# A change to a kernel

A Trainium2 kernel in Tile for eight cores. Each change is traced through the code before it is run; then its result is given, and at the end why.

## The inputs

From the reference program:

~~~python
D_MODEL = 1024
BATCH = 1
SEQ = 2048
DEPTH = 1
HEAD_DIM = 64
FOX_HEADS = 8
DIFF_HEADS = 4
FOX_WIDTH = FOX_HEADS * HEAD_DIM
DIFF_WIDTH = DIFF_HEADS * 2 * HEAD_DIM
MIX_WIDTH = FOX_WIDTH + DIFF_WIDTH
IN_WIDTH = 3 * FOX_WIDTH + FOX_HEADS + 3 * DIFF_WIDTH
D_FF = ((8 * D_MODEL // 3 + 255) // 256) * 256
BLOCK_Q = 128
EPS = 1e-6
kernel_name = "fox_diffattn_hybrid_adaln"
_drawn_inputs = setup_float32
def setup_float32(seed: int = 0) -> dict:
    key = jax.random.key(0)
    ks = jax.random.split(key, 20)
    f32 = jnp.float32
    nrm = lambda k, shape, s: jax.random.normal(k, shape, f32) * s
    d = D_MODEL
    return {
        "x": nrm(ks[0], (BATCH, SEQ, d), 1.0),
        "c": nrm(ks[1], (BATCH, d), 1.0),
        "ln1_g": 1.0 + nrm(ks[2], (DEPTH, d), 0.02),
        "ln2_g": 1.0 + nrm(ks[3], (DEPTH, d), 0.02),
        "w_ada": nrm(ks[4], (DEPTH, d, 6 * d), 0.5 * d ** -0.5),
        "b_ada": nrm(ks[5], (DEPTH, 6 * d), 0.02),
        "w_in": nrm(ks[6], (DEPTH, d, IN_WIDTH), d ** -0.5),
        "b_f": 1.5 + nrm(ks[7], (DEPTH, FOX_HEADS), 0.1),
        "fox_qk_g": 1.0 + nrm(ks[8], (DEPTH, 2, HEAD_DIM), 0.02),
        "diff_qk_g": 1.0 + nrm(ks[9], (DEPTH, 2, HEAD_DIM), 0.02),
        "diff_lam": nrm(ks[10], (DEPTH, 4, HEAD_DIM), 0.1),
        "diff_norm_g": 1.0 + nrm(ks[11], (DEPTH, 2 * HEAD_DIM), 0.02),
        "w_out": nrm(ks[12], (DEPTH, MIX_WIDTH, d), MIX_WIDTH ** -0.5),
        "w_gate": nrm(ks[13], (DEPTH, d, D_FF), d ** -0.5),
        "w_up": nrm(ks[14], (DEPTH, d, D_FF), d ** -0.5),
        "w_down": nrm(ks[15], (DEPTH, D_FF, d), D_FF ** -0.5),
    }
def setup_float32(seed=0):
    import zlib
    import numpy as np
    out = dict(_drawn_inputs(seed))
    spreads = {}
    factors = {'ln1_g': 8.0,
     'ln2_g': 8.0,
     'b_f': 8.0,
     'fox_qk_g': 8.0,
     'diff_qk_g': 8.0,
     'diff_lam': 3.723,
     'diff_norm_g': 26.131}
    for name, (base, spread) in spreads.items():
        noise = np.random.default_rng([zlib.crc32(name.encode()), seed]).standard_normal(out[name].shape)
        drawn = base * np.exp(spread * noise) if base else spread * noise
        out[name] = __import__('jax').numpy.asarray(drawn.astype(out[name].dtype))
    for name, factor in factors.items():
        out[name] = (out[name] * factor).astype(out[name].dtype)
    return out
def setup_inputs():
    return {k: jnp.asarray(v).astype(jnp.bfloat16) for k, v in setup_float32(0).items()}
~~~

## The kernel

This version passes the check below.

~~~python
import numpy as np
import concourse.bass as bass
import concourse.tile as tile
from concourse import mybir
AF = mybir.ActivationFunctionType
ALU = mybir.AluOpType
AX = mybir.AxisListType
BF = mybir.dt.bfloat16
FH = mybir.dt.float16
F32 = mybir.dt.float32
PSUM = bass.MemoryType.PSUM
ALL = [list(range(8))]
D = 1024
S = 2048
NF = 22
EPS = 1e-6
SC = 64.0
NEG = -1.0e30
def input_shard_spec():
    return {}
def kernel(tc, ins, outs):
    nc = tc.nc
    out = outs[0]
    pid = nc.sync.partition_id()
    slopes = np.array([2.0 ** (-2.0 * (r // 2 + 1)) for r in range(8)])
    pidx = np.arange(128)
    tab = np.zeros((8, 128, 18), np.float32)
    for r in range(8):
        for t in range(16):
            tab[r, :, t] = slopes[r] / SC * (128 * t + pidx)
        tab[r, :, 16] = 1.0 if r % 2 == 0 else 0.0
        tab[r, :, 17] = 0.0 if r % 2 == 0 else 1.0
    tabd = nc.inline_tensor(tab, name="percore")
    cst = np.zeros((128, 4, 128), np.float32)
    cst[:, 0] = np.eye(128)
    cst[:, 1] = pidx[:, None] <= pidx[None, :]
    cst[:, 2] = np.where(pidx[:, None] <= pidx[None, :], 0.0, NEG)
    cst[:, 3] = np.where(pidx[None, :] <= pidx[:, None], 0.0, NEG)
    cstd = nc.inline_tensor(cst, name="consts")
    with (
        tc.tile_pool(name="perm", bufs=1) as perm,
        tc.tile_pool(name="psum", bufs=1, space=PSUM) as pp,
        tc.tile_pool(name="dram", bufs=1, space=bass.MemoryType.DRAM) as dram,
    ):
        csf = perm.tile([128, 2, 128], F32, name="csf")
        idf = csf[:, 0, :]
        trif = csf[:, 1, :]
        idb = perm.tile([128, 128], BF, name="idb")
        idh = perm.tile([128, 128], FH, name="idh")
        onesf = perm.tile([128, 128], F32, name="onesf")
        onesb = perm.tile([128, 128], BF, name="onesb")
        pc = perm.tile([128, 18], F32, name="pc")
        nc.vector.memset(onesf[:], 1.0)
        nc.vector.memset(onesb[:], 1.0)
        gate = perm.tile([128, 8, 2816], BF, name="gate")
        wout = perm.tile([128, 8, D], BF, name="wout", tag="wo")
        recv = [perm.tile([128, 8, 192], BF, name=f"recv{g}") for g in range(2)]
        xown = perm.tile([128, 2, D], BF, name="xown")
        x2 = perm.tile([128, 2, D], F32, name="x2")
        g1b = perm.tile([128, D], BF, name="g1b")
        g2b = perm.tile([128, D], BF, name="g2b")
        mod48 = perm.tile([128, 48], F32, name="mod48")
        r16 = perm.tile([128, 16], F32, name="r16")
        a1 = perm.tile([128, 8], F32, name="a1")
        a2 = perm.tile([128, 8], F32, name="a2")
        vecT = perm.tile([128, 65], F32, name="vecT")
        small = perm.tile([128, 64], F32, name="small")
        modrow = perm.tile([4, 128], F32, name="modrow")
        modrow2 = perm.tile([4, 128], F32, name="modrow2")
        gdn = perm.tile([128, 1], F32, name="gdn")
        mhalf = perm.tile([128, 1], F32, name="mhalf")
        nc.vector.memset(mhalf[:], -0.5)
        epsc = perm.tile([128, 1], F32, name="epsc")
        nc.vector.memset(epsc[:], EPS)
        def rstd_ln(dst, ssq, n):
            nc.scalar.activation(dst, ssq, AF.Ln, bias=epsc[:], scale=1.0 / n)
            nc.scalar.activation(dst, dst, AF.Exp, scale=-0.5)
        def rstd_of(dst, ssq, n):
            nc.gpsimd.tensor_scalar(dst, ssq, 1.0 / n, EPS, ALU.mult, ALU.add)
            nc.gpsimd.tensor_tensor(dst, dst, mhalf[:, 0:1].to_broadcast(list(dst.shape)) if len(dst.shape) == 2 else mhalf[:, 0:1].unsqueeze(2).to_broadcast(list(dst.shape)), ALU.pow)
        nc.scalar.preload_act_table_set("natural_log_exp_and_others")
        attp = tc.tile_pool(name="attp", bufs=1)
        att = attp.__enter__()
        earlyp = tc.tile_pool(name="early", bufs=1, side="right")
        early = earlyp.__enter__()
        x0 = ins["x"][0]
        vecc = early.tile([8, 128], BF, name="vecc")
        vec = early.tile([128, 128], BF, name="vec")
        modrecv = early.tile([4, 8, 128], F32, name="modrecv", tag="u", bufs=2)
        modrecv2 = att.tile([4, 8, 128], F32, name="modrecv2")
        cmask = att.tile([128, 512], BF, name="cmask")
        maskT = att.tile([128, 128], BF, name="maskT")
        nc.scalar.dma_start(csf[:], cstd[:, 0:2, :])
        nc.scalar.dma_start(vecc[:], ins["c"][0].rearrange("(a b) -> a b", b=128))
        wada = early.tile([128, 8, 256], BF, name="wada", tag="xT2")
        wsrc = ins["w_ada"][0].rearrange("(k p) n -> p k n", p=128)
        nc.sync.dma_start(wada[:], wsrc[:, :, bass.ds(pid * 256, 256)])
        xst = early.tile([128, 2, D], BF, name="xst", tag="xT1")
        nc.sync.dma_start(xst[:], x0[bass.ds(pid * 256, 256), :].rearrange("(q p) d -> p q d", p=128))
        nc.scalar.dma_start(vec[0:8, :], ins["ln1_g"][0].rearrange("(a b) -> a b", b=128))
        nc.scalar.dma_start(vec[16:64, :], ins["b_ada"][0].rearrange("(a b) -> a b", b=128))
        nc.scalar.dma_start(vec[8:16, :], ins["ln2_g"][0].rearrange("(a b) -> a b", b=128))
        nc.scalar.dma_start(vec[64:65, :], ins["diff_norm_g"][0].unsqueeze(0))
        xn = []
        def loadx(t):
            xt = early.tile([128, D], BF, name=f"xn{t}", tag="xn", bufs=4)
            nc.sync.dma_start(xt[:], x0[128 * t:128 * t + 128, :])
            xn.append(xt)
        for t in range(4):
            loadx(t)
        wraw = early.tile([128, 8, 449], BF, name="wraw")
        w0 = ins["w_in"][0].rearrange("(k p) n -> p k n", p=128)
        for dst, n, off in ((0, 64, pid * 64), (64, 64, pid * 64 + 512), (128, 64, pid * 64 + 1544),
                            (192, 64, pid * 64 + 2056), (256, 1, pid + 1536), (257, 64, pid * 64 + 1024),
                            (321, 128, (pid // 2) * 128 + 2568)):
            nc.sync.dma_start(wraw[:, :, dst:dst + n], w0[:, :, bass.ds(off, n)], allow_slow_non_contiguous=True)
        bfb = early.tile([128, 1], BF, name="bfb")
        nc.sync.dma_start(bfb[:], ins["b_f"][:, bass.ds(pid, 1)].to_broadcast([128, 1]), allow_slow_non_contiguous=True)
        nc.sync.dma_start(pc[:], tabd[bass.ds(pid, 1), :, :].rearrange("a p c -> (a p) c"))
        gqt = early.tile([4, 64], BF, name="gqt")
        nc.sync.dma_start(gqt[0:2, :], ins["fox_qk_g"][0])
        nc.sync.dma_start(gqt[2:4, :], ins["diff_qk_g"][0])
        lamb = early.tile([128, 4, 64], BF, name="lamb")
        nc.sync.dma_start(lamb[:], ins["diff_lam"][:].to_broadcast([128, 4, 64]))
        csl = early.tile([128, 2, 128], F32, name="csl", tag="sq", bufs=2)
        nc.sync.dma_start(csl[:], cstd[:, 2:4, :])
        wadb = early.tile([128, 8, 512], BF, name="wadb", tag="xT3")
        for t in range(4, 16):
            loadx(t)
            if t == 7:
                nc.sync.dma_start(wadb[:], wsrc[:, :, bass.ds(pid * 512 + 2048, 512)])
        nc.vector.tensor_copy(idb[:], idf)
        sel = att.tile([4, 4, 128], BF, name="sel")
        nc.vector.tensor_copy(sel[:], csf[0:4, 0, 0:4].unsqueeze(2).to_broadcast([4, 4, 128]))
        bada4 = att.tile([4, 4, 128], BF, name="bada4")
        for i, off in ((0, 2048), (2, 5120)):
            nc.sync.dma_start(bada4[:, i:i + 2, :], ins["b_ada"][0][off:off + 1024].rearrange("(r j f) -> j r f", r=2, j=4))
        nc.vector.tensor_copy(idh[:], idf)
        flow = []
        def load(dst, src):
            d = nc.sync.dma_start(dst, src)
            if len(flow) >= 2:
                tc.add_manual_dep(d.ins, flow[-2].ins.name,
                                  mybir.DependencyInfo(mybir.DependencyClass.Sync, mybir.DependencyReason.DATA),
                                  reason="at most two weight loads in flight, so that exchanges do not queue behind them")
            flow.append(d)
        xv = x0.rearrange("(g a s p) d -> g a s p d", g=2, a=8, s=8)
        for g in range(2):
            load(xown[:, g, :], xv[g][:, bass.ds(pid, 1), :, :].rearrange("a s p d -> a (s p) d"))
        wosrc = ins["w_out"][0].rearrange("(k p) n -> p k n", p=128)
        for k in range(0, 8, 2):
            load(wout[:, k:k + 2, :], wosrc[:, k:k + 2, :])
        gsrc = ins["w_gate"][0].rearrange("(k p) n -> p k n", p=128)
        for k in range(8):
            load(gate[:, k, :], gsrc[:, k, :])
        xT = {}
        def xtrans(t):
            c, q = divmod(t, 4)
            if q == 0:
                xT[c] = early.tile([128, 8, 512], BF, name=f"xT{c}", tag=f"xT{c}")
            ps = pp.tile([128, 8, 128], BF, name="psx", tag="s2", bufs=2)
            for k in range(8):
                nc.tensor.transpose(ps[:, k, :], xn[t][:, 128 * k:128 * k + 128], idb[:])
            if t >= 4 or t % 2 == 1:
                nc.scalar.copy(xT[c][:, :, 128 * q:128 * q + 128], ps[:])
            else:
                nc.vector.tensor_copy(xT[c][:, :, 128 * q:128 * q + 128], ps[:])
        psc = pp.tile([128, 8], BF, name="psc", tag="tp")
        nc.tensor.transpose(psc[:], vecc[:], idb[0:8, 0:8])
        cT = small[:, 24:32]
        nc.vector.tensor_copy(cT, psc[:])
        nc.vector.tensor_scalar(small[:, 0:8], cT, -1.0, 80.0, ALU.mult, ALU.min)
        nc.scalar.activation(small[:, 0:8], small[:, 0:8], AF.Exp)
        nc.vector.tensor_scalar(small[:, 0:8], small[:, 0:8], 1.0, None, ALU.add)
        nc.vector.reciprocal(small[:, 8:16], small[:, 0:8])
        condh = perm.tile([128, 8], FH, name="condh")
        nc.vector.tensor_tensor(condh[:], cT, small[:, 8:16], ALU.mult)
        for t in range(4):
            xtrans(t)
        psm = pp.tile([128, 8], F32, name="psm", tag="u")
        for j in range(2):
            for k in range(8):
                nc.tensor.matmul(psm[:, j:j + 1], wada[:, k, 128 * j:128 * j + 128], condh[:, k:k + 1],
                                 start=(k == 0), stop=(k == 7))
        junk = early.tile([128, 2, D], BF, name="junk", tag="wp")
        ss = small[:, 16:18]
        nc.vector.tensor_tensor_reduce(junk[:, 0, :], xst[:, 0, :], xst[:, 0, :], 1.0, 0.0, ALU.mult, ALU.add, ss[:, 0:1])
        nc.scalar.activation(junk[:, 1, :], xst[:, 1, :], AF.Square, accum_out=ss[:, 1:2])
        pay = perm.tile([128, 4], F32, name="pay")
        rstd_ln(pay[:, 2:4], ss, D)
        nc.vector.tensor_copy(pay[:, 0:2], psm[:, 0:2])
        psr = pp.tile([4, 128], F32, name="psr", tag="tp")
        nc.tensor.transpose(psr[:], pay[:], idf)
        nc.vector.tensor_copy(modrow[:], psr[:])
        with tc.collective(replica_groups=ALL, shared_outs=[modrecv[:]], sems=1) as cc:
            inc = cc.remote_dma_broadcast_einops(modrecv[:], modrow[:], remote_sem=cc.sems[0], repeat="R p f -> S p R f")
            cc.wait_inc(cc.sems[0], inc, acquire=[modrecv[:]])
        psv = pp.tile([128, 80], BF, name="psv", tag="tp")
        nc.tensor.transpose(psv[:, 0:65], vec[0:65, :], idb[0:65, 0:65])
        nc.vector.tensor_copy(vecT[:], psv[:, 0:65])
        psb = pp.tile([128, 8, 4], F32, name="psb", tag="tp")
        for r in range(8):
            nc.tensor.transpose(psb[:, r, :], modrecv[:, r, :], csf[0:4, 0, 0:4])
        nc.vector.tensor_tensor(mod48[:, 0:16].rearrange("p (r j) -> p r j", j=2), psb[:, :, 0:2],
                                vecT[:, 16:32].rearrange("p (r j) -> p r j", j=2), ALU.add)
        nc.vector.tensor_copy(r16[:].rearrange("p (r j) -> p r j", j=2), psb[:, :, 2:4])
        nc.vector.scalar_tensor_tensor(a1[:], mod48[:, 8:16], 1.0, vecT[:, 0:8], ALU.add, ALU.mult)
        wp = early.tile([128, 8, 449], FH, name="wp", tag="wp")
        for k in range(8):
            nc.vector.tensor_scalar(wp[:, k, :], wraw[:, k, :], a1[:, k:k + 1], None, ALU.mult)
        shb = early.tile([128, 8, 128], FH, name="shb")
        nc.vector.tensor_copy(shb[:], mod48[:, 0:8].unsqueeze(2).to_broadcast([128, 8, 128]))
        bbc = early.tile([128, 449], F32, name="bbc")
        def bias():
            psbias = pp.tile([128, 449], F32, name="psbias", tag="tp")
            for k in range(8):
                nc.tensor.matmul(psbias[:], shb[:, k, :], wraw[:, k, :], start=(k == 0), stop=(k == 7))
            nc.vector.tensor_copy(bbc[:], psbias[:])
            nc.vector.tensor_tensor(bbc[:, 256:257], bbc[:, 256:257], bfb[:], ALU.add)
        psg = pp.tile([64, 4], BF, name="psg", tag="tp")
        nc.tensor.transpose(psg[:], gqt[:], idb[0:4, 0:4])
        gk = perm.tile([128, 2], F32, name="gk")
        gt4 = perm.tile([64, 4], F32, name="gt4")
        nc.vector.tensor_copy(gt4[:], psg[:])
        nc.vector.memset(gk[:], 1.0)
        for i in range(2):
            nc.vector.scalar_tensor_tensor(gk[0:64, i:i + 1], gt4[:, 2 * i:2 * i + 1], 0.125,
                                           gt4[:, 2 * i + 1:2 * i + 2], ALU.mult, ALU.mult)
        lprod = early.tile([128, 2, 64], F32, name="lprod")
        lsum = early.tile([128, 2], F32, name="lsum")
        sj = perm.tile([128, 1], F32, name="sj")
        lv = lamb[:].rearrange("p (a b) f -> p a b f", b=2)
        nc.vector.tensor_tensor(lprod[:], lv[:, :, 0, :], lv[:, :, 1, :], ALU.mult)
        nc.vector.tensor_reduce(lsum[:], lprod[:], axis=AX.X, op=ALU.add)
        nc.scalar.activation(lsum[:], lsum[:], AF.Exp)
        nc.vector.tensor_tensor(sj[:], lsum[:, 1:2], lsum[:, 0:1], ALU.subtract)
        nc.vector.tensor_scalar(sj[:], sj[:], -0.2, None, ALU.add)
        nc.vector.scalar_tensor_tensor(sj[:], sj[:], pc[:, 17:18], pc[:, 16:17], ALU.mult, ALU.add)
        nc.vector.memset(cmask[:, 0:384], 0.0)
        nc.vector.tensor_copy(cmask[:, 384:512], csl[:, 1, :])
        nc.vector.tensor_copy(maskT[:], csl[:, 0, :])
        V = att.tile([128, 16, 194], BF, name="V")
        nc.gpsimd.memset(V[:, :, 0:1], 1.0)
        nc.gpsimd.memset(V[:, :, 193:194], 1.0)
        stg = [early.tile([128, 4, 4, 128], FH, name=f"stg{i}") for i in range(2)]
        mst = [att.tile([128, 4, 128], FH, name=f"mst{i}") for i in range(2)]
        for i in range(2):
            nc.gpsimd.memset(stg[i][:, :, :, 64:128], 0.0)
            nc.gpsimd.memset(stg[i][:, :, 0, 64:66], SC)
            nc.gpsimd.memset(stg[i][:, :, 2, 64:65], SC)
            nc.gpsimd.memset(stg[i][:, :, 1, 96:97], SC)
            nc.gpsimd.memset(stg[i][:, :, 3, 96:97], SC)
            nc.gpsimd.memset(mst[i][:], 0.0)
        Q, K = [], []
        for c in range(4):
            Q.append(att.tile([128, 2, 512], FH, name=f"Q{c}"))
            K.append(att.tile([128, 2, 512], FH, name=f"K{c}"))
        carry = att.tile([128, 5], F32, name="carry")
        nc.vector.memset(carry[:, 0:1], 0.0)
        def inproj(c):
            u = early.tile([128, 4, 257], F32, name="u", tag="u", bufs=2)
            ssq = early.tile([128, 4, 4], F32, name="ssq", tag="ssq", bufs=2)
            for q in range(4):
                t = 4 * c + q
                tg = ("u", "po0", "po1")[t % 3] if c < 3 else ("u", "s2")[t % 2]
                ps = pp.tile([128, 449], F32, name="psu", tag=tg, bufs=(2 if tg in ("s1", "s2") else 1))
                for k in range(8):
                    nc.tensor.matmul(ps[:], xT[c][:, k, 128 * q:128 * q + 128], wp[:, k, :], start=(k == 0), stop=(k == 7))
                    if k % 2 == 1 and k < 7:
                        yield 2 * 449
                if c == 0 and q == 0:
                    bias()
                vt = early.tile([128, 449], F32, name="vt", tag="vt", bufs=2)
                nc.scalar.activation(vt[:], ps[:], AF.Copy, scale=r16[:, t:t + 1])
                nc.gpsimd.tensor_tensor(u[:, q, :], vt[:, 0:257], bbc[:, 0:257], ALU.add)
                nc.gpsimd.tensor_tensor(V[:, t, 1:193], vt[:, 257:449], bbc[:, 257:449], ALU.add)
                sq = early.tile([128, 4, 64], F32, name="sq", tag="sq", bufs=2)
                nc.scalar.activation(sq[:], u[:, q, 0:256].rearrange("p (a b) -> p a b", b=64), AF.Square)
                nc.vector.tensor_reduce(ssq[:, q, :], sq[:], axis=AX.X, op=ALU.add)
                yield 2 * 449
            rs = early.tile([128, 4, 4], F32, name="rs", tag="rs", bufs=2)
            rstd_ln(rs[:], ssq[:], 64)
            az = early.tile([128, 4], F32, name="az", tag="az", bufs=2)
            lf = early.tile([128, 4], F32, name="lf", tag="lf", bufs=2)
            zf = u[:, :, 256]
            nc.vector.scalar_tensor_tensor(az[:], zf, -1.0, zf, ALU.mult, ALU.min)
            nc.scalar.activation(az[:], az[:], AF.Exp)
            nc.scalar.activation(az[:], az[:], AF.Ln, bias=1.0)
            nc.vector.scalar_tensor_tensor(lf[:], zf, 0.0, az[:], ALU.min, ALU.subtract)
            lfs[c] = lf
            nc.gpsimd.tensor_copy(lfp[c][:, 0:1], carry[:, c:c + 1])
            for q in range(4):
                dst = lfp[c][:, q + 1:q + 2] if q < 3 else carry[:, c + 1:c + 2]
                nc.gpsimd.tensor_tensor(dst, lfp[c][:, q:q + 1], lf[:, q:q + 1], ALU.add)
            st = stg[c % 2]
            nc.gpsimd.tensor_copy(st[:, :, 3, 64], pc[:, 4 * c:4 * c + 4])
            for q in range(4):
                eng = nc.gpsimd if q == 0 else nc.vector
                eng.tensor_tensor(st[:, q, :, 0:64], u[:, q, 0:256].rearrange("p (a b) -> p a b", b=64),
                                  rs[:, q, :].unsqueeze(2).to_broadcast([128, 4, 64]), ALU.mult)
        lfs = {}
        lfp = [early.tile([128, 4], F32, name=f"lfp{c}") for c in range(4)]
        def qkt(c):
            st, lf = stg[c % 2], lfs[c]
            pscum = pp.tile([128, 4], F32, name="pscum", tag="tp")
            nc.tensor.matmul(pscum[:], trif, lf[:], start=True, stop=False)
            nc.tensor.matmul(pscum[:], onesf[:], lfp[c][:], start=False, stop=True)
            nc.vector.tensor_scalar(st[:, :, 1, 64], pscum[:], -1.0 / SC, None, ALU.mult)
            nc.vector.scalar_tensor_tensor(st[:, :, 1, 65], pscum[:], -1.0 / SC, st[:, :, 1, 64], ALU.mult, ALU.subtract)
            yield 1024
            for base, dst, tg in ((0, Q, "tp"), (1, K, "s2")):
                ps = pp.tile([128, 2, 512], FH, name="psq", tag=tg, bufs=(1 if tg == "tp" else 2))
                for m in range(2):
                    for q in range(4):
                        nc.tensor.transpose(ps[:, m, 128 * q:128 * q + 128], st[:, q, base + 2 * m, :], idh[:])
                    if dst is K:
                        nc.scalar.activation(K[c][:, m, :], ps[:, m, :], AF.Copy, scale=gk[:, m:m + 1])
                    yield 512
                if dst is Q:
                    nc.vector.tensor_copy(Q[c][:], ps[:])
        def pass1(c):
            pm = att.tile([128, 2, 4, 4], F32, name="pm", tag="pm", bufs=2)
            units = []
            for m in range(2):
                full = [(q, kc) for q in range(4) for kc in range(c)]
                for i in range(4):
                    units += [(m,) + f for f in full[i * c:(i + 1) * c]] + [(m, i, c)]
            nu = 0
            for m, q, kc in units:
                n = 512 if kc < c else 128 * (q + 1)
                tg = ("s1", "s1", "u")[nu % 3] if c == 2 else "s1"
                nu += 1
                ps = pp.tile([128, 512], F32, name="ps1", tag=tg, bufs=(2 if tg == "s1" else 1))
                nc.tensor.matmul(ps[:, 0:n], Q[c][:, m, 128 * q:128 * q + 128], K[kc][:, m, 0:n], start=True, stop=True)
                if kc < c:
                    nc.vector.tensor_reduce(pm[:, m, q, kc:kc + 1], ps[:], axis=AX.X, op=ALU.max)
                else:
                    jk = att.tile([128, 512], BF, name="jk", tag="jk", bufs=1)
                    nc.vector.tensor_tensor_reduce(jk[:, 0:n], ps[:, 0:n], cmask[:, 512 - n:512], 1.0, NEG, ALU.add, ALU.max, pm[:, m, q, kc:kc + 1])
                yield n
            yield 1024
            mx = att.tile([128, 2, 4], F32, name="mx", tag="mx", bufs=2)
            nc.vector.tensor_reduce(mx[:], pm[:, :, :, 0:c + 1], axis=AX.X, op=ALU.max)
            ms = mst[c % 2]
            for m, col in ((0, 96), (1, 32)):
                nc.vector.tensor_scalar(ms[:, :, col], mx[:, m, :], -1.0 / SC, None, ALU.mult)
            yield 1024
            ps = pp.tile([128, 512], FH, name="psmx", tag="tp")
            for q in range(4):
                nc.tensor.transpose(ps[:, 128 * q:128 * q + 128], ms[:, q, :], idh[:])
            nc.vector.tensor_copy(Q[c][96:97, 0, :], ps[96:97, :])
            nc.scalar.copy(Q[c][96:97, 1, :], ps[32:33, :])
            yield 512
        def pass2(c):
            po = [pp.tile([128, 512], F32, name=f"po{i}", tag=f"po{i}") for i in range(2)]
            fox = [po[1][:, 129 + 65 * q:129 + 65 * q + 65] for q in range(4)]
            dif = [po[0][:, 129 * q:129 * q + 129] for q in range(3)] + [po[1][:, 0:129]]
            started = [False, False]
            nk = 4 * c + 4
            def pv(m, kt, q0, pt):
                for q in range(q0, 4):
                    if m == 0:
                        o, b, rhs = fox[q], 1, V[:, kt, 0:65]
                    else:
                        o, b, rhs = dif[q], (0 if q < 3 else 1), V[:, kt, 65:194]
                    nc.tensor.matmul(o, pt[:, 128 * (q - q0):128 * (q - q0) + 128], rhs, start=not started[b],
                                     stop=(kt == 4 * c + q), skip_group_check=True)
                    started[b] = True
                return (4 - q0) * (65 if m == 0 else 129)
            pend = []
            for m in (0, 1):
                for kt in range(nk):
                    q0 = max(0, kt - 4 * c)
                    n = 512 - 128 * q0
                    tg = ("s2", "s2", "tp")[kt % 3] if c >= 1 else "s2"
                    ps = pp.tile([128, 512], F32, name="ps2", tag=tg, bufs=(2 if tg == "s2" else 1))
                    kc, ki = divmod(kt, 4)
                    nc.tensor.matmul(ps[:, 0:n], K[kc][:, m, 128 * ki:128 * ki + 128], Q[c][:, m, 128 * q0:512], start=True, stop=(kt < 4 * c))
                    if kt >= 4 * c:
                        nc.tensor.matmul(ps[:, 0:128], idb[:], maskT[:], start=False, stop=True)
                    pt = att.tile([128, 512], BF, name="pt", tag="pt", bufs=4)
                    nc.scalar.activation(pt[:, 0:n], ps[:, 0:n], AF.Exp)
                    pend.append((m, kt, q0, pt))
                    yield n
                    if len(pend) > 2:
                        yield pv(*pend.pop(0))
            while pend:
                yield pv(*pend.pop(0))
            at = att.tile([128, 4, 192], BF, name="at", tag="at", bufs=2)
            ri = att.tile([128, 8], F32, name="ri", tag="ri", bufs=2)
            fx = po[1][:, 129:389].rearrange("p (q e) -> p q e", e=65)
            d3 = po[0][:, 0:387].rearrange("p (q e) -> p q e", e=129)
            nc.vector.reciprocal(ri[:, 0:4], fx[:, :, 0])
            nc.vector.reciprocal(ri[:, 4:7], d3[:, :, 128])
            nc.vector.reciprocal(ri[:, 7:8], po[1][:, 128:129])
            nc.vector.tensor_scalar(ri[:, 4:8], ri[:, 4:8], sj[:], None, ALU.mult)
            nc.vector.tensor_tensor(at[:, :, 0:64], fx[:, :, 1:65], ri[:, 0:4].unsqueeze(2).to_broadcast([128, 4, 64]), ALU.mult)
            nc.vector.tensor_tensor(at[:, 0:3, 64:192], d3[:, :, 0:128], ri[:, 4:7].unsqueeze(2).to_broadcast([128, 3, 128]), ALU.mult)
            nc.vector.tensor_scalar(at[:, 3, 64:192], po[1][:, 0:128], ri[:, 7:8], None, ALU.mult)
            rv = recv[c // 2][64 * (c % 2):64 * (c % 2) + 64, :, :]
            with tc.collective(replica_groups=ALL, shared_outs=[rv], sems=1) as cc:
                inc = cc.remote_dma_broadcast_einops(rv, at[:], remote_sem=cc.sems[0], rearrange="R (S pl) q c -> S (q pl) R c")
                cc.wait_inc(cc.sems[0], inc, acquire=[rv])
            yield 0
        def xtr(c):
            for t in range(4 * c, 4 * c + 4):
                xtrans(t)
                yield 1024
        def mods2a():
            psm2 = pp.tile([128, 8], F32, name="psm2", tag="tp")
            for j in range(4):
                for k in range(8):
                    nc.tensor.matmul(psm2[:, j:j + 1], wadb[:, k, 128 * j:128 * j + 128], condh[:, k:k + 1],
                                     start=(k == 0), stop=(k == 7))
            pay2 = perm.tile([128, 4], F32, name="pay2")
            nc.vector.tensor_copy(pay2[:], psm2[:, 0:4])
            yield 512
            psr2 = pp.tile([4, 128], F32, name="psr2", tag="tp")
            nc.tensor.transpose(psr2[:], pay2[:], idf)
            nc.vector.tensor_copy(modrow2[:], psr2[:])
            yield 512
        def mods2():
            psb = pp.tile([128, 8, 4], F32, name="psb2", tag="tp")
            for r in range(8):
                nc.tensor.transpose(psb[:, r, :], modrecv2[:, r, :], csf[0:4, 0, 0:4])
            nc.vector.tensor_tensor(mod48[:, 16:48].rearrange("p (r j) -> p r j", j=4), psb[:],
                                    vecT[:, 32:64].rearrange("p (r j) -> p r j", j=4), ALU.add)
            nc.vector.scalar_tensor_tensor(a2[:], mod48[:, 32:40], 1.0, vecT[:, 8:16], ALU.add, ALU.mult)
            nc.vector.tensor_scalar(gdn[:], vecT[:, 64:65], 0.8, None, ALU.mult)
            yield 512
            modb = att.tile([4, 4, 128], BF, name="modb", tag="pt", bufs=4)
            nc.gpsimd.tensor_tensor(modb[:, 0:2, :], modrecv2[:, 0:2, :], bada4[:, 0:2, :], ALU.add)
            nc.gpsimd.tensor_tensor(modb[:, 2:4, :], modrecv2[:, 6:8, :], bada4[:, 2:4, :], ALU.add)
            for dst, base, f in ((g1b, 0, 1.0), (g2b, 2, 0.5)):
                for h in range(2):
                    psd = pp.tile([128, 512], F32, name="psd", tag="u")
                    for j in range(4):
                        nc.tensor.matmul(psd[:, 128 * j:128 * j + 128], sel[:, j, :], modb[:, base + h, :], start=True, stop=True)
                    nc.scalar.activation(dst[:, 512 * h:512 * h + 512], psd[:], AF.Copy, scale=f)
                    yield 512
        def chain(*gs):
            for g in gs:
                yield from g
        T_IN = 4 * 8 * 449
        T_QK = 1024 + 2048
        T_X = 4096
        def tot1(c):
            return 8 * 512 * c + 2 * 1280 + 512 + 2048
        def tot2(c):
            return (8 * c) * 512 + 2 * 1280 + (16 * c + 10) * 194
        def merge(*streams):
            live = [[0, tot, g, a, b] for g, tot, a, b in streams]
            while live:
                s = min(live, key=lambda e: e[3] + (e[4] - e[3]) * e[0] / e[1])
                try:
                    s[0] += next(s[2])
                except StopIteration:
                    live.remove(s)
        late = late2 = latep = late2p = up = down = None
        def exch2():
            with tc.collective(replica_groups=ALL, shared_outs=[modrecv2[:]], sems=1) as cc:
                inc = cc.remote_dma_broadcast_einops(modrecv2[:], modrow2[:], remote_sem=cc.sems[0], repeat="R p f -> S p R f")
                cc.wait_inc(cc.sems[0], inc, acquire=[modrecv2[:]])
            yield 1
        def open_late():
            nonlocal late, latep, up
            earlyp.__exit__(None, None, None)
            latep = tc.tile_pool(name="late", bufs=1, side="right", reuse_waits="tile")
            late = latep.__enter__()
            up = late.tile([128, 8, 2816], BF, name="up")
            usrc = ins["w_up"][0].rearrange("(k p) n -> p k n", p=128)
            for n0 in (0, 1408):
                for k in range(0, 8, 2):
                    load(up[:, k:k + 2, n0:n0 + 1408], usrc[:, k:k + 2, n0:n0 + 1408])
            yield 1
        def open_down():
            nonlocal late2, late2p, down
            attp.__exit__(None, None, None)
            late2p = tc.tile_pool(name="late2", bufs=1, reuse_waits="tile")
            late2 = late2p.__enter__()
            down = late2.tile([128, NF, D], BF, name="down")
            dsrc = ins["w_down"][0].rearrange("(f p) n -> p f n", p=128)
            for f in range(0, NF, 2):
                load(down[:, f:f + 2, :], dsrc[:, f:f + 2, :])
            yield 1
        h2T = [None, None]
        def outproj(g):
            rv = recv[g][:].rearrange("p (h j) c -> p h j c", j=2)
            dsum = late.tile([128, 4, 128], F32, name="dsum", tag="dsum", bufs=1)
            nc.gpsimd.tensor_tensor(dsum[:], rv[:, :, 0, 64:192], rv[:, :, 1, 64:192], ALU.add)
            fo = late.tile([128, 4, 128], BF, name="fo", tag="fo", bufs=1)
            nc.gpsimd.tensor_copy(fo[:].rearrange("p a (j c) -> p a j c", j=2), rv[:, :, :, 0:64])
            dsq = late.tile([128, 4, 128], F32, name="dsq", tag="yt", bufs=2)
            nc.scalar.activation(dsq[:], dsum[:], AF.Square)
            s4 = late.tile([128, 4], F32, name="s4", tag="s4", bufs=2)
            nc.vector.tensor_reduce(s4[:], dsq[:], axis=AX.X, op=ALU.add)
            rstd_of(s4[:], s4[:], 128)
            dn = late.tile([128, 4, 128], BF, name="dn", tag="dn", bufs=1)
            nc.vector.tensor_tensor(dn[:], dsum[:], s4[:].unsqueeze(2).to_broadcast([128, 4, 128]), ALU.mult)
            yield 1024
            ps = pp.tile([128, 8, 128], BF, name="psmt", tag="tp")
            for k in range(4):
                nc.tensor.transpose(ps[:, k, :], fo[:, k, :], idb[:])
            for k in range(4):
                nc.tensor.transpose(ps[:, 4 + k, :], dn[:, k, :], idb[:])
            yield 1024
            mixT = late.tile([128, 8, 128], BF, name="mixT", tag="mh", bufs=1)
            nc.vector.tensor_copy(mixT[:, 0:4, :], ps[:, 0:4, :])
            nc.vector.tensor_scalar(mixT[:, 4:8, :], ps[:, 4:8, :], gdn[:], None, ALU.mult)
            s1 = late.tile([128, 4], F32, name="s1", tag="s1t", bufs=2)
            hn = late.tile([128, D], BF, name="hn", tag="mh2", bufs=1)
            for h in range(2):
                po = pp.tile([128, 512], F32, name="pso", tag=(("u", "tp")[h] if g == 0 else f"po{h}"))
                for k in range(8):
                    nc.tensor.matmul(po[:], mixT[:, k, :], wout[:, k, 512 * h:512 * h + 512], start=(k == 0), stop=(k == 7))
                    yield 512
                hs = slice(512 * h, 512 * h + 512)
                nc.vector.tensor_tensor(x2[:, g, hs], po[:], g1b[:, hs], ALU.mult)
                nc.gpsimd.tensor_tensor(x2[:, g, hs], x2[:, g, hs], xown[:, g, hs], ALU.add)
                nc.scalar.activation(hn[:, hs], x2[:, g, hs], AF.Square, accum_out=s1[:, h:h + 1])
            nc.vector.tensor_tensor(s1[:, 2:3], s1[:, 0:1], s1[:, 1:2], ALU.add)
            rstd_of(s1[:, 3:4], s1[:, 2:3], D)
            nc.scalar.activation(hn[:, 0:512], x2[:, g, 0:512], AF.Copy, scale=s1[:, 3:4])
            nc.vector.tensor_scalar(hn[:, 512:1024], x2[:, g, 512:1024], s1[:, 3:4], None, ALU.mult)
            yield 4096
            ps = pp.tile([128, 8, 128], BF, name="psht", tag="tp")
            for k in range(8):
                nc.tensor.transpose(ps[:, k, :], hn[:, 128 * k:128 * k + 128], idb[:])
            ht = late.tile([128, 8, 128], BF, name=f"h2T{g}")
            for k in range(8):
                if k % 3 == 2:
                    nc.scalar.activation(ht[:, k, :], ps[:, k, :], AF.Identity, scale=a2[:, k:k + 1], bias=mod48[:, 24 + k:25 + k])
                else:
                    nc.vector.tensor_scalar(ht[:, k, :], ps[:, k, :], a2[:, k:k + 1], mod48[:, 24 + k:25 + k], ALU.mult, ALU.add)
            h2T[g] = ht
            yield 1024
        T_O = 1024 + 1024 + 8192 + 4096 + 1024
        acts = [None, None]
        ntile = [0]
        def gateup(g, lone):
            acts[g] = late.tile([128, NF, 128], BF, name=f"actT{g}")
            actT = acts[g]
            for f0 in range(0, NF, 2):
                tags = ("u",) if f0 < 2 * lone else ("u", "s1", "s1") if g == 0 else ("u", "s1", "s1", "s2", "s2")
                tg = tags[ntile[0] % len(tags)]
                ntile[0] += 1
                ps = pp.tile([128, 4, 128], F32, name="pgu", tag=tg, bufs=(2 if tg in ("s1", "s2") else 1))
                for w, b in ((gate, 0), (up, 2)):
                    for i in range(2):
                        f = f0 + i
                        for k in range(8):
                            nc.tensor.matmul(ps[:, b + i, :], w[:, k, 128 * f:128 * f + 128], h2T[g][:, k, :], start=(k == 0), stop=(k == 7))
                        yield 1024
                sl = late.tile([128, 2, 128], F32, name="sl", tag="sl", bufs=3)
                nc.scalar.activation(sl[:], ps[:, 0:2, :], AF.Tanh, scale=0.5)
                nc.vector.scalar_tensor_tensor(sl[:], sl[:], 1.0, ps[:, 0:2, :], ALU.add, ALU.mult)
                nc.vector.tensor_tensor(actT[:, f0:f0 + 2, :], sl[:], ps[:, 2:4, :], ALU.mult)
        GU = 4096 // 2
        def downp(g):
            actT = acts[g]
            og8g = perm.tile([128, 2, 8, 512], BF, name=f"og8{g}", tag="wo")
            for h in range(2):
                py = pp.tile([128, 512], F32, name="py", tag=f"po{h}")
                for f in range(NF):
                    nc.tensor.matmul(py[:], actT[:, f, :], down[:, f, 512 * h:512 * h + 512], start=(f == 0), stop=(f == NF - 1))
                    yield 512
                hs = slice(512 * h, 512 * h + 512)
                og = late.tile([128, 512], BF, name="og", tag="og", bufs=2)
                yt = late.tile([128, 512], F32, name="yt", tag="yt", bufs=2)
                nc.vector.tensor_tensor(yt[:], py[:], g2b[:, hs], ALU.mult)
                nc.vector.tensor_tensor(og[:], yt[:], x2[:, g, hs], ALU.add)
                og8 = og8g[:, h]
                with tc.collective(replica_groups=ALL, shared_outs=[og8], sems=1) as cc:
                    inc = cc.remote_dma_broadcast_einops(og8, og[:], remote_sem=cc.sems[0], repeat="R p f -> S p R f")
                    cc.wait_inc(cc.sems[0], inc, acquire=[og8])
                ov = out[0].rearrange("(g a s p) d -> g a p s d", g=2, a=8, s=8)
                for a in range(8):
                    nc.sync.dma_start(ov[g, a][:, :, hs], og8[16 * a:16 * a + 16, :, :])
        merge(
            (inproj(0), T_IN, 15, 25), (inproj(1), T_IN, 25, 36), (inproj(2), T_IN, 36, 50), (inproj(3), T_IN, 50, 68),
            (xtr(1), T_X, 17, 24), (xtr(2), T_X, 25, 35), (xtr(3), T_X, 37, 49), (mods2a(), 1024, 35, 36.5), (exch2(), 1, 46, 47),
            (qkt(0), T_QK, 29, 31), (qkt(1), T_QK, 40, 42.5), (qkt(2), T_QK, 54, 57), (qkt(3), T_QK, 71, 73), (open_late(), 1, 73.5, 74),
            (pass1(0), tot1(0), 31.5, 40), (pass1(1), tot1(1), 43, 52), (pass1(2), tot1(2), 58, 76), (pass1(3), tot1(3), 76, 96),
            (pass2(0), tot2(0), 45, 53), (pass2(1), tot2(1), 53, 66), (pass2(2), tot2(2), 78, 95), (pass2(3), tot2(3), 98, 118),
            (open_down(), 1, 118.5, 119), (mods2(), 512 * 5, 69, 74),
            (outproj(0), T_O, 74.5, 84), (gateup(0, 4), NF * GU, 86, 140),
            (outproj(1), T_O, 124, 138), (downp(0), 22528, 141, 152),
            (gateup(1, 0), NF * GU, 152, 176), (downp(1), 22528, 176, 188),
        )
        late2p.__exit__(None, None, None)
        latep.__exit__(None, None, None)
~~~

## The check

Each version is built for the chip and then run in the instruction-level simulator with its race detector on. The run must end, and the outputs must be finite and agree with the reference within bounds. A version can fail by a data race, a semaphore race, a deadlock, NaN or inf, wrong values, a read of memory that it has not written, or a refusal by the build. The simulator fills memory that was never written with NaN and refuses most reads of bytes that still belong to an earlier tile. Tile gives a tile its slot at its first write; tiles of one tag take their slots in the order in which the code first writes them, while other ready work may be reordered; a deadlock over slots is found when the kernel is built.

## Change 1, to the kernel above

~~~diff
--- before.py
+++ after.py
@@ -92,11 +92,9 @@
         maskT = att.tile([128, 128], BF, name="maskT")
         nc.scalar.dma_start(csf[:], cstd[:, 0:2, :])
         nc.scalar.dma_start(vecc[:], ins["c"][0].rearrange("(a b) -> a b", b=128))
-        wada = early.tile([128, 8, 256], BF, name="wada", tag="xT2")
+        wada = early.tile([128, 8, 256], BF, name="wada", tag="xT1")
         wsrc = ins["w_ada"][0].rearrange("(k p) n -> p k n", p=128)
         nc.sync.dma_start(wada[:], wsrc[:, :, bass.ds(pid * 256, 256)])
-        xst = early.tile([128, 2, D], BF, name="xst", tag="xT1")
-        nc.sync.dma_start(xst[:], x0[bass.ds(pid * 256, 256), :].rearrange("(q p) d -> p q d", p=128))
         nc.scalar.dma_start(vec[0:8, :], ins["ln1_g"][0].rearrange("(a b) -> a b", b=128))
         nc.scalar.dma_start(vec[16:64, :], ins["b_ada"][0].rearrange("(a b) -> a b", b=128))
         nc.scalar.dma_start(vec[8:16, :], ins["ln2_g"][0].rearrange("(a b) -> a b", b=128))
@@ -106,7 +104,7 @@
             xt = early.tile([128, D], BF, name=f"xn{t}", tag="xn", bufs=4)
             nc.sync.dma_start(xt[:], x0[128 * t:128 * t + 128, :])
             xn.append(xt)
-        for t in range(4):
+        for t in range(2):
             loadx(t)
         wraw = early.tile([128, 8, 449], BF, name="wraw")
         w0 = ins["w_in"][0].rearrange("(k p) n -> p k n", p=128)
@@ -114,6 +112,10 @@
                             (192, 64, pid * 64 + 2056), (256, 1, pid + 1536), (257, 64, pid * 64 + 1024),
                             (321, 128, (pid // 2) * 128 + 2568)):
             nc.sync.dma_start(wraw[:, :, dst:dst + n], w0[:, :, bass.ds(off, n)], allow_slow_non_contiguous=True)
+        for t in range(2, 4):
+            loadx(t)
+        xst = early.tile([128, 2, D], BF, name="xst", tag="xT2")
+        nc.sync.dma_start(xst[:], x0[bass.ds(pid * 256, 256), :].rearrange("(q p) d -> p q d", p=128))
         bfb = early.tile([128, 1], BF, name="bfb")
         nc.sync.dma_start(bfb[:], ins["b_f"][:, bass.ds(pid, 1)].to_broadcast([128, 1]), allow_slow_non_contiguous=True)
         nc.sync.dma_start(pc[:], tabd[bass.ds(pid, 1), :, :].rearrange("a p c -> (a p) c"))
@@ -124,6 +126,7 @@
         nc.sync.dma_start(lamb[:], ins["diff_lam"][:].to_broadcast([128, 4, 64]))
         csl = early.tile([128, 2, 128], F32, name="csl", tag="sq", bufs=2)
         nc.sync.dma_start(csl[:], cstd[:, 2:4, :])
+        junk = early.tile([128, 2, D], BF, name="junk", tag="xT3")
         wadb = early.tile([128, 8, 512], BF, name="wadb", tag="xT3")
         for t in range(4, 16):
             loadx(t)
@@ -144,9 +147,9 @@
                                   mybir.DependencyInfo(mybir.DependencyClass.Sync, mybir.DependencyReason.DATA),
                                   reason="at most two weight loads in flight, so that exchanges do not queue behind them")
             flow.append(d)
-        xv = x0.rearrange("(g a s p) d -> g a s p d", g=2, a=8, s=8)
+        xv = x0.rearrange("(g p s) d -> g s p d", g=2, s=8)
         for g in range(2):
-            load(xown[:, g, :], xv[g][:, bass.ds(pid, 1), :, :].rearrange("a s p d -> a (s p) d"))
+            load(xown[:, g, :], xv[g][bass.ds(pid, 1), :, :].rearrange("s p d -> (s p) d"))
         wosrc = ins["w_out"][0].rearrange("(k p) n -> p k n", p=128)
         for k in range(0, 8, 2):
             load(wout[:, k:k + 2, :], wosrc[:, k:k + 2, :])
@@ -182,32 +185,44 @@
             for k in range(8):
                 nc.tensor.matmul(psm[:, j:j + 1], wada[:, k, 128 * j:128 * j + 128], condh[:, k:k + 1],
                                  start=(k == 0), stop=(k == 7))
-        junk = early.tile([128, 2, D], BF, name="junk", tag="wp")
-        ss = small[:, 16:18]
-        nc.vector.tensor_tensor_reduce(junk[:, 0, :], xst[:, 0, :], xst[:, 0, :], 1.0, 0.0, ALU.mult, ALU.add, ss[:, 0:1])
-        nc.scalar.activation(junk[:, 1, :], xst[:, 1, :], AF.Square, accum_out=ss[:, 1:2])
         pay = perm.tile([128, 4], F32, name="pay")
-        rstd_ln(pay[:, 2:4], ss, D)
         nc.vector.tensor_copy(pay[:, 0:2], psm[:, 0:2])
-        psr = pp.tile([4, 128], F32, name="psr", tag="tp")
-        nc.tensor.transpose(psr[:], pay[:], idf)
-        nc.vector.tensor_copy(modrow[:], psr[:])
-        with tc.collective(replica_groups=ALL, shared_outs=[modrecv[:]], sems=1) as cc:
-            inc = cc.remote_dma_broadcast_einops(modrecv[:], modrow[:], remote_sem=cc.sems[0], repeat="R p f -> S p R f")
-            cc.wait_inc(cc.sems[0], inc, acquire=[modrecv[:]])
+        psr = pp.tile([2, 128], F32, name="psr", tag="tp")
+        nc.tensor.transpose(psr[:], pay[:, 0:2], idf)
+        nc.vector.tensor_copy(modrow[0:2, :], psr[:])
+        with tc.collective(replica_groups=ALL, shared_outs=[modrecv[0:2, :, :]], sems=1) as cc:
+            inc = cc.remote_dma_broadcast_einops(modrecv[0:2, :, :], modrow[0:2, :], remote_sem=cc.sems[0], repeat="R p f -> S p R f")
+            cc.wait_inc(cc.sems[0], inc, acquire=[modrecv[0:2, :, :]])
+        ss = small[:, 16:20]
+        for t in range(4):
+            if t % 2 == 0:
+                nc.scalar.activation(junk[:, 0, :], xn[t][:], AF.Square, accum_out=ss[:, t:t + 1])
+            else:
+                nc.vector.tensor_tensor_reduce(junk[:, 1, :], xn[t][:], xn[t][:], 1.0, 0.0, ALU.mult, ALU.add, ss[:, t:t + 1])
+        rstd_ln(r16[:, 0:4], ss, D)
+        so = small[:, 20:22]
+        nc.vector.tensor_tensor_reduce(junk[:, 1, :], xst[:, 0, :], xst[:, 0, :], 1.0, 0.0, ALU.mult, ALU.add, so[:, 0:1])
+        nc.scalar.activation(junk[:, 0, :], xst[:, 1, :], AF.Square, accum_out=so[:, 1:2])
+        rstd_ln(pay[:, 2:4], so, D)
+        rrecv = early.tile([128, 8, 2], F32, name="rrecv")
+        def exch1b():
+            with tc.collective(replica_groups=ALL, shared_outs=[rrecv[:]], sems=1) as cc:
+                inc = cc.remote_dma_broadcast_einops(rrecv[:], pay[:, 2:4], remote_sem=cc.sems[0], repeat="R p f -> S p R f")
+                cc.wait_inc(cc.sems[0], inc, acquire=[rrecv[:]])
+            nc.vector.tensor_copy(r16[:, 4:16].rearrange("p (r j) -> p r j", j=2), rrecv[:, 2:8, :])
         psv = pp.tile([128, 80], BF, name="psv", tag="tp")
         nc.tensor.transpose(psv[:, 0:65], vec[0:65, :], idb[0:65, 0:65])
         nc.vector.tensor_copy(vecT[:], psv[:, 0:65])
-        psb = pp.tile([128, 8, 4], F32, name="psb", tag="tp")
+        psb = pp.tile([128, 8, 2], F32, name="psb", tag="tp")
         for r in range(8):
-            nc.tensor.transpose(psb[:, r, :], modrecv[:, r, :], csf[0:4, 0, 0:4])
-        nc.vector.tensor_tensor(mod48[:, 0:16].rearrange("p (r j) -> p r j", j=2), psb[:, :, 0:2],
+            nc.tensor.transpose(psb[:, r, :], modrecv[0:2, r, :], csf[0:2, 0, 0:2])
+        nc.vector.tensor_tensor(mod48[:, 0:16].rearrange("p (r j) -> p r j", j=2), psb[:],
                                 vecT[:, 16:32].rearrange("p (r j) -> p r j", j=2), ALU.add)
-        nc.vector.tensor_copy(r16[:].rearrange("p (r j) -> p r j", j=2), psb[:, :, 2:4])
         nc.vector.scalar_tensor_tensor(a1[:], mod48[:, 8:16], 1.0, vecT[:, 0:8], ALU.add, ALU.mult)
         wp = early.tile([128, 8, 449], FH, name="wp", tag="wp")
         for k in range(8):
             nc.vector.tensor_scalar(wp[:, k, :], wraw[:, k, :], a1[:, k:k + 1], None, ALU.mult)
+        exch1b()
         shb = early.tile([128, 8, 128], FH, name="shb")
         nc.vector.tensor_copy(shb[:], mod48[:, 0:8].unsqueeze(2).to_broadcast([128, 8, 128]))
         bbc = early.tile([128, 449], F32, name="bbc")
@@ -226,7 +241,7 @@
         for i in range(2):
             nc.vector.scalar_tensor_tensor(gk[0:64, i:i + 1], gt4[:, 2 * i:2 * i + 1], 0.125,
                                            gt4[:, 2 * i + 1:2 * i + 2], ALU.mult, ALU.mult)
-        lprod = early.tile([128, 2, 64], F32, name="lprod")
+        lprod = early.tile([128, 2, 64], F32, name="lprod", tag="sq", bufs=2)
         lsum = early.tile([128, 2], F32, name="lsum")
         sj = perm.tile([128, 1], F32, name="sj")
         lv = lamb[:].rearrange("p (a b) f -> p a b f", b=2)
@@ -262,7 +277,7 @@
             ssq = early.tile([128, 4, 4], F32, name="ssq", tag="ssq", bufs=2)
             for q in range(4):
                 t = 4 * c + q
-                tg = ("u", "po0", "po1")[t % 3] if c < 3 else ("u", "s2")[t % 2]
+                tg = ("u", "po0", "po1")[t % 3] if c < 2 else ("u", "s2")[t % 2]
                 ps = pp.tile([128, 449], F32, name="psu", tag=tg, bufs=(2 if tg in ("s1", "s2") else 1))
                 for k in range(8):
                     nc.tensor.matmul(ps[:], xT[c][:, k, 128 * q:128 * q + 128], wp[:, k, :], start=(k == 0), stop=(k == 7))
@@ -399,7 +414,7 @@
             nc.vector.tensor_scalar(at[:, 3, 64:192], po[1][:, 0:128], ri[:, 7:8], None, ALU.mult)
             rv = recv[c // 2][64 * (c % 2):64 * (c % 2) + 64, :, :]
             with tc.collective(replica_groups=ALL, shared_outs=[rv], sems=1) as cc:
-                inc = cc.remote_dma_broadcast_einops(rv, at[:], remote_sem=cc.sems[0], rearrange="R (S pl) q c -> S (q pl) R c")
+                inc = cc.remote_dma_broadcast_einops(rv, at[:], remote_sem=cc.sems[0], rearrange="R (pl S) q c -> S (q pl) R c")
                 cc.wait_inc(cc.sems[0], inc, acquire=[rv])
             yield 0
         def xtr(c):
@@ -558,24 +573,23 @@
         GU = 4096 // 2
         def downp(g):
             actT = acts[g]
-            og8g = perm.tile([128, 2, 8, 512], BF, name=f"og8{g}", tag="wo")
-            for h in range(2):
-                py = pp.tile([128, 512], F32, name="py", tag=f"po{h}")
+            og8g = perm.tile([128, 8, D], BF, name=f"og8{g}", tag="wo")
+            ov = out[0].rearrange("(g p s) d -> g p s d", g=2, s=8)
+            for i, (n0, n) in enumerate(((0, 512), (512, 512)) if g == 0 else ((0, 512), (512, 256), (768, 256))):
+                py = pp.tile([128, 512], F32, name="py", tag=f"po{i % 2}")
                 for f in range(NF):
-                    nc.tensor.matmul(py[:], actT[:, f, :], down[:, f, 512 * h:512 * h + 512], start=(f == 0), stop=(f == NF - 1))
-                    yield 512
-                hs = slice(512 * h, 512 * h + 512)
+                    nc.tensor.matmul(py[:, 0:n], actT[:, f, :], down[:, f, n0:n0 + n], start=(f == 0), stop=(f == NF - 1))
+                    yield n
+                hs = slice(n0, n0 + n)
                 og = late.tile([128, 512], BF, name="og", tag="og", bufs=2)
                 yt = late.tile([128, 512], F32, name="yt", tag="yt", bufs=2)
-                nc.vector.tensor_tensor(yt[:], py[:], g2b[:, hs], ALU.mult)
-                nc.vector.tensor_tensor(og[:], yt[:], x2[:, g, hs], ALU.add)
-                og8 = og8g[:, h]
+                nc.vector.tensor_tensor(yt[:, 0:n], py[:, 0:n], g2b[:, hs], ALU.mult)
+                nc.vector.tensor_tensor(og[:, 0:n], yt[:, 0:n], x2[:, g, hs], ALU.add)
+                og8 = og8g[:, :, hs]
                 with tc.collective(replica_groups=ALL, shared_outs=[og8], sems=1) as cc:
-                    inc = cc.remote_dma_broadcast_einops(og8, og[:], remote_sem=cc.sems[0], repeat="R p f -> S p R f")
+                    inc = cc.remote_dma_broadcast_einops(og8, og[:, 0:n], remote_sem=cc.sems[0], repeat="R p f -> S p R f")
                     cc.wait_inc(cc.sems[0], inc, acquire=[og8])
-                ov = out[0].rearrange("(g a s p) d -> g a p s d", g=2, a=8, s=8)
-                for a in range(8):
-                    nc.sync.dma_start(ov[g, a][:, :, hs], og8[16 * a:16 * a + 16, :, :])
+                nc.sync.dma_start(ov[g][:, :, hs], og8)
         merge(
             (inproj(0), T_IN, 15, 25), (inproj(1), T_IN, 25, 36), (inproj(2), T_IN, 36, 50), (inproj(3), T_IN, 50, 68),
             (xtr(1), T_X, 17, 24), (xtr(2), T_X, 25, 35), (xtr(3), T_X, 37, 49), (mods2a(), 1024, 35, 36.5), (exch2(), 1, 46, 47),
~~~

### Trace

1. Hunks in order.
 - `wada` moves from tag `xT2` to `xT1`. `xst` leaves `xT1`.
 - The first `loadx` loop covers t = 0 and 1. Loads 2 and 3, then `xst` under tag `xT2`, follow the `wraw` loads.
 - `junk` is named under tag `xT3` before `wadb`, whose DMA sits inside the `loadx` loop.
 - `xown` takes rows by `(g p s)` instead of `(g a s p)`.
 - The first exchange sends two rows (`modrow[0:2]`). Row statistics come from `xn[0..3]` for `r16[:, 0:4]`, and from `xst` through `rrecv` for `r16[:, 4:16]`. `psb` shrinks to [128, 8, 2].
 - `lprod` joins tag `sq`. `inproj(2)` uses PSUM tags `u` and `s2`.
 - The attention exchange splits rows as `(pl S)`.
 - `downp` uses one [128, 8, 1024] buffer, two or three column pieces, and one output DMA per piece.

2. Tag `xT1` (one slot): `wada` is written first. `xT[1]` follows, written in `xtr(1)`. The readers of `wada` are the `psm` matmuls, which need only `condh`. `condh` comes from `vecc`, so the release of `wada` depends on nothing late. Tag `xT2` holds `xst` and then `xT[2]`. The readers of `xst` are the two squares into `so`, and these write `junk`, so `xT2` depends on step 3.

3. Tag `xT3`, pool `early`, bufs 1, one slot of 8192 bytes (`wadb` is 8 * 512 * 2; `junk` is 4096). The names appear as `junk`, `wadb`, `xT[3]`. Which is written first? The line `junk = early.tile(... tag="xT3")` writes nothing. The first write to `wadb` is `nc.sync.dma_start(wadb[:], ...)` at t == 7 of the load loop. The first write to `junk` is `nc.scalar.activation(junk[:, 0, :], xn[t][:], AF.Square, ...)`, far below, after the first collective. A slot is given at first write, and tiles of a tag are first written in code order, so the order is `wadb`, `junk`, `xT[3]`. Before the change `junk` was under `wp`, followed only by `wp` itself, so it waited for nobody.

4. `junk` therefore needs `wadb` released. The only reads of `wadb` are the 32 matmuls in `mods2a`, `nc.tensor.matmul(psm2[:, j:j + 1], wadb[:, k, ...], condh[:, k:k + 1], ...)`. Could these run early, as ready work out of order? Their inputs are ready early: `condh` needs only `vecc`. Their output is `psm2`, PSUM tag `tp`, bufs 1. That tag also follows code order, so the tiles ahead of it count.

5. Tag `tp` by the schedule in `merge`: `psc`, `psr`, `psv`, `psb`, `psg` are written before `merge`. `psbias` comes from `bias()` inside `inproj(0)` (15 to 25). `qkt(0)` runs from 29 to 31 with `pscum` and then the Q half of `psq`. `mods2a` starts at 35. `merge` picks the stream of least projected position, so `qkt(0)`, positions 29 to 31, is emitted before `mods2a` at 35. So `pscum` of `qkt(0)` must be written and released before `psm2` gets the bank.

6. What does `pscum` need? `nc.tensor.matmul(pscum[:], trif, lf[:], ...)` reads `lf` of chunk 0. `lf` reads `zf = u[:, :, 256]`, all four q. `u[:, q, :]` reads `vt`, and `vt` is `nc.scalar.activation(vt[:], ps[:], AF.Copy, scale=r16[:, t:t + 1])` for t = 0 to 3. `r16[:, 0:4]` is now written by `rstd_ln(r16[:, 0:4], ss, D)`, and `ss` is the accumulator output of the four squares that write `junk`.

7. The cycle closes: `junk` waits for the slot of `wadb`. `wadb` is released by the `psm2` matmuls. `psm2` waits for bank `tp` behind `pscum`. `pscum` waits for `lf`, `u`, `vt`, `r16[:, 0:4]`, `ss`, and so `junk`. No edge in this chain depends on timing.

8. Could `wadb` be delayed so that `junk` comes first? Its load follows `loadx(4)` to `loadx(7)` on the sync queue. `xn` has four slots, so `loadx(4)` needs one of `xn[0]` to `xn[3]` released. Each of these is now also read by one of the four squares, which needs `junk`. If the queue order is kept, `loadx(4)` waits for `junk` while `junk` stands behind `wadb` in its tag, and `wadb` stands behind `loadx(4)`: a second, shorter cycle. If the load is moved ahead, the cycle of step 7 remains.

9. Row statistics apart from that: `ss` is `small[:, 16:20]`, `so` is `small[:, 20:22]`, `cT` is `small[:, 24:32]`; nothing overlaps. Columns 2 and 3 of `pay` are written by `rstd_ln(pay[:, 2:4], so, D)` before `exch1b()`, and `r16[:, 4:16]` takes ranks 2 to 7, two tiles each: tiles 4 to 15. `exch1b` contains no `yield`, so calling it executes it.

10. First exchange: `psr` is [2, 128], `pay[:, 0:2]` transposes into it, and `psb` transposes `modrecv[0:2, r, :]` by a 2 x 2 identity. Rows 2 and 3 of `modrecv` and `modrow` are written by nobody and are no longer read. This closes.

11. Row mapping: with p = 8 * pl + S, token 512c + 128q + 8pl + S lands on partition 64 * (c % 2) + 16q + pl of rank S. Eight times that partition plus S is the token within half g, which matches `xown` by `(g p s)` and `ov` by `(g p s)`. The values agree.

12. `lprod` (512 bytes) fits a 1024-byte `sq` slot; `csl` and `lprod` hold the two slots, and their readers do not depend on `inproj`. `downp(1)` yields 22 * (512 + 256 + 256) = 22528, as declared; the third piece reuses `po0` after `yt` of the first has read it. `inproj(2)` on `s2` shares with `psx` and `psq`; that bank order was not followed further.

13. Weighing: the slot cycle through tag `xT3` is certain on every schedule and is met when the kernel is built, before any value is computed. The forecast is a deadlock over slots, caused by writing `junk` after `wadb` in one slot while `wadb` is released only by work that depends on `junk`. The remaining hunks followed above give no earlier fault.

Verdict before the run: it deadlocks (chance of passing: 6 in 100).

### Result

The version deadlocked.

~~~text
concourse.bass_interp.DeadlockException: Deadlock detected!
Tile xn4_184 (needed by I-185, InstDMACopy from kernel.py::105) is waiting for a slot of tag 'xn' of pool 'early' (bufs=4); all of that tag's slots are held by xn0_154, xn1_156, xn2_166, xn3_168.
Tile junk_182 (needed by I-307, InstActivation from kernel.py::199) is waiting for a slot of tag 'xT3' of pool 'early' (bufs=1); all of that tag's slots are held by wadb_183.
Tile psu_504 (needed by I-505, InstMatmult from kernel.py::283) is waiting for a slot of tag 'u' of pool 'psum' (bufs=1); all of that tag's slots are held by psu_404.
If the tiles on a line above must be live at the same time, raise bufs= for their tag or give some of them another tag.
Core 0, ins I-187, InstDMACopy from kernel.py::105 deadlocked waiting for instruction I-185, InstDMACopy from kernel.py::105 to start in instruction I-187
Core 0, ins I-189, InstDMACopy from kernel.py::105 deadlocked waiting for instruction I-187, InstDMACopy from kernel.py::105 to start in instruction I-189
Core 0, ins I-206, InstDMACopy from kernel.py::105 deadlocked waiting for instruction I-204, InstDMACopy from kernels/tile_own_4
~~~

## Trying a fix

Steps 7 and 8 found it: `junk_182` (I-307) waits in `xT3` behind `wadb_183`, and `xn4_184` (I-185) waits for `xn`. `junk` needs a slot freed without row statistics; `wp` gives one, with `wp` its only later tile, and adds no bytes. The message is cut at its end.

~~~diff
--- before.py
+++ after.py
@@ -127,5 +127,5 @@
         csl = early.tile([128, 2, 128], F32, name="csl", tag="sq", bufs=2)
         nc.sync.dma_start(csl[:], cstd[:, 2:4, :])
-        junk = early.tile([128, 2, D], BF, name="junk", tag="xT3")
+        junk = early.tile([128, 2, D], BF, name="junk", tag="wp")
         wadb = early.tile([128, 8, 512], BF, name="wadb", tag="xT3")
         for t in range(4, 16):
~~~

`junk` becomes the first tile of `wp`, and its squares need only `xn[0]` to `xn[3]` and `xst`, so both cycles open. Tile `wp` then waits for those squares, none of which needs it. Its 7184 bytes cover the 4096 of `junk`, so the pool does not grow. What remains is a fault hidden so far in the `s2` order of `inproj(2)`, the two-row exchange or the `(pl S)` split; none shows in the code. Chance of passing: 83 in 100.

The patched version passed the check.

The run confirms that, with `junk` in `wp`, neither slot cycle remains; the patched version was not run on a chip. The patch cures the fault. It gives up one part of the change: `wp` again waits for the squares that write `junk`, now those of `xn[0]` to `xn[3]` as well as `xst`. Placing the `wadb` load and `loadx(4)` onward below the squares in the code would be another place to mend. No run tested the remaining hunks one by one.

## Why change 1 failed

The rule that decides is the one stated with the check: a slot is given at the first write, and tiles of one tag are first written in code order, so a declaration placed first reserves nothing. Before the change `junk` lay under `wp`, where no earlier tile stood ahead of it, and `xn[0]` to `xn[3]` were read by transposes alone, so neither the row statistics nor the load ring could wait for `wadb`.

On a chip. The build stops while the instructions are being ordered, so no program exists and nothing reaches a chip.

The trace in hindsight. Steps 3 to 7 decided it and hold: step 3 took the order of the tag from the first writes, and steps 4 to 7 followed the release of `wadb` back to `junk`. Step 8 named the `xn4` wait that the message prints. Its queue loop was conditional, and `wadb_183` already holding the slot points to the other branch, in which the load goes ahead and the cycle of step 7 remains. Recounting confirms 32 matmuls, 8192 against 4096 bytes, tiles 4 to 15 from ranks 2 to 7, and 22528. Step 12 left the `s2` order of `inproj(2)` open, and did not list `ps2` of `pass2(0)`, which uses that tag too; the patched version keeps those lines and did not deadlock. No second fault showed.

To carry over. When a scratch tile moves to a one-slot tag, order the tag by first writes rather than by `tile()` calls, then follow the earlier tile's last reader, PSUM tags included, to see whether it needs the scratch result. Also check whether the scratch work has become a reader that holds a load ring ahead of that tile's own load.
